# A change to a kernel

A Trainium2 kernel in raw Bass. Each change is traced through the code before it is run; then its result is given, and at the end why.

## The inputs

From the reference program:

~~~python
D_MODEL = 1024
BATCH = 1
SEQ = 512
DEPTH = 2
DEC_BATCH = 8
DEC_SEQ = 16
PAST_LEN = 1024
CHUNK = 64
HEAD_DIM = 64
H_RET = 6
H_SWA = 6
KV_SWA = 2
G_SWA = H_SWA // KV_SWA
H_CA = 4
MIX_WIDTH = (H_RET + H_SWA + H_CA) * HEAD_DIM
SWA_WINDOW = 128
SWA_PREV_CHUNKS = SWA_WINDOW // CHUNK
SWA_ROWS = SWA_PREV_CHUNKS * CHUNK
CA_PREV_CHUNKS = 8
CA_ROWS = CA_PREV_CHUNKS * CHUNK
REL_CLIP = 128
N_REL = 2 * REL_CLIP + 1
D_FF = 2816
CONV_W = 3
EPS = 1e-6
ROPE_BASE = 10000.0
NEG_INF = -1e30
SPLIT_HEADS = (H_RET, H_RET, H_RET, H_RET, H_SWA, KV_SWA, KV_SWA, H_CA, H_CA, H_CA)
SPLIT_SIZES = tuple(h * HEAD_DIM for h in SPLIT_HEADS)
IN_COLS = sum(SPLIT_SIZES)
kernel_name = "hybrid_streaming_encoder_step"
_drawn_inputs = setup_inputs
def setup_inputs(seed: int = 0) -> dict:
    key = jax.random.key(seed)
    ks = jax.random.split(key, 24)
    f32 = jnp.float32
    def nrm(k, shape, scale):
        return jax.random.normal(k, shape, f32) * scale
    swa_rows = min(SWA_ROWS, PAST_LEN)
    ca_rows = min(CA_ROWS, PAST_LEN)
    return {
        "x_prompt": nrm(ks[0], (BATCH, SEQ, D_MODEL), 1.0),
        "x_sample": nrm(ks[1], (DEC_BATCH, DEC_SEQ, D_MODEL), 1.0),
        "cache_swa_k": nrm(ks[2], (DEPTH, DEC_BATCH, swa_rows, KV_SWA, HEAD_DIM), 1.0),
        "cache_swa_v": nrm(ks[3], (DEPTH, DEC_BATCH, swa_rows, KV_SWA, HEAD_DIM), 1.0),
        "cache_ca_k": nrm(ks[4], (DEPTH, DEC_BATCH, ca_rows, H_CA, HEAD_DIM), 1.0),
        "cache_ca_v": nrm(ks[5], (DEPTH, DEC_BATCH, ca_rows, H_CA, HEAD_DIM), 1.0),
        "state_ret": nrm(ks[6], (DEPTH, DEC_BATCH, H_RET, HEAD_DIM, HEAD_DIM), 1.0),
        "state_ffn_conv": nrm(ks[7], (DEPTH, DEC_BATCH, CONV_W - 1, D_FF), 1.0),
        "w_in": nrm(ks[8], (DEPTH, D_MODEL, IN_COLS), D_MODEL ** -0.5),
        "w_out": nrm(ks[9], (DEPTH, MIX_WIDTH, D_MODEL), MIX_WIDTH ** -0.5),
        "attn_sinks": nrm(ks[10], (DEPTH, H_SWA), 0.5),
        "rel_bias_table": nrm(ks[11], (DEPTH, N_REL, H_CA), 0.1),
        "norm_mix": 1.0 + nrm(ks[12], (DEPTH, D_MODEL), 0.01),
        "norm_ffn": 1.0 + nrm(ks[13], (DEPTH, D_MODEL), 0.01),
        "w_gate": nrm(ks[14], (DEPTH, D_MODEL, D_FF), D_MODEL ** -0.5),
        "w_up": nrm(ks[15], (DEPTH, D_MODEL, D_FF), D_MODEL ** -0.5),
        "conv_w": nrm(ks[16], (DEPTH, CONV_W, D_FF), CONV_W ** -0.5),
        "conv_b": nrm(ks[17], (DEPTH, D_FF), 0.01),
        "w_down": nrm(ks[18], (DEPTH, D_FF, D_MODEL), D_FF ** -0.5),
        "norm_final": 1.0 + nrm(ks[19], (D_MODEL,), 0.01),
    }
def setup_inputs(seed=0):
    import zlib
    import numpy as np
    out = dict(_drawn_inputs(seed))
    spreads = {}
    factors = {'attn_sinks': 64.0,
     'rel_bias_table': 4.815,
     'norm_mix': 3.362,
     'norm_ffn': 4.892,
     'conv_b': 7.32,
     'norm_final': 32.353}
    for name, (base, spread) in spreads.items():
        noise = np.random.default_rng([zlib.crc32(name.encode()), seed]).standard_normal(out[name].shape)
        drawn = base * np.exp(spread * noise) if base else spread * noise
        out[name] = jnp.asarray(drawn.astype(out[name].dtype))
    for name, factor in factors.items():
        out[name] = (out[name] * factor).astype(out[name].dtype)
    return out
~~~

## The kernel

This version passes the check below. Parts that the changes do not touch are left out, as marked.

~~~python
import concourse.bass as bass
from concourse import mybir
from contextlib import ExitStack
F32 = mybir.dt.float32
F32R = mybir.dt.float32r
ALU = mybir.AluOpType
ACT = mybir.ActivationFunctionType
AX = mybir.AxisListType
DEPTH, D_MODEL, D_FF, HEAD_DIM = 2, 1024, 2816, 64
SEQ, STREAMS, STEP = 512, 8, 16
P = 128
PROMPT_BLOCKS = SEQ // P
# ... lines 13 to 102 left out
    def wait(self, engine, layer, key):
        engine.wait_ge(self.sem, layer * len(self.keys) + self.place[key])
def build(nc, x_in, consts, w_in, w_out, w_gu, w_down, gains, gain_final, conv_par, sinks, sinks_rows, rel, rel_rows,
# ... lines 106 to 108 left out
    with ctx:
# ... lines 110 to 184 left out
            ROT = sb("ROT", [P, 768], scope=under)
            AR = sb("AR", [P, 2 * 768], scope=under)
        STAB = sb("STAB", [P, CA_CACHE + STEP])
        TAB = sb("TAB", [P, H_CA, CA_CACHE])
        MS = sb("MS", [P, 5, P])
        CO = sb("CO", [P, 4, P])
        with ExitStack() as under:
            QC = sb("QC", [P, STREAMS, 2, 2 * STEP], scope=under)
            ZC = sb("ZC", [P, 4, P], scope=under)
            QS = sb("QS", [P, STREAMS, SWA_ROWS], scope=under)
            PROBS = sb("PROBS", [P, 2, CA_CACHE + STEP], scope=under)
            TURNED = sb("TURNED", [P, 2, 640], scope=under)
        QKT = sb("QKT", [P, 6, FRAMES])
        PSUM = ctx.enter_context(nc.psum_tensor("PSUM", [P, 8, 512], F32))
        def const(name):
            return CONST[:, _C[name][0]:_C[name][1]]
        IDENT, ONES = const("ident"), const("ones")
        WINDOW = const("window")
        raw_loaded = [sem(f"raw_loaded{s}") for s in range(2)]
        hi_ready = [sem(f"hi_ready{s}") for s in range(2)]
        lo_ready = [sem(f"lo_ready{s}") for s in range(2)]
        unit_used = [sem(f"unit_used{s}") for s in range(2)]
        const_loaded, once_loaded, gain_loaded = sem("const_loaded"), sem("once_loaded"), sem("gain_loaded")
        SP_X, ACT_X = (2, 3, 5, 7), (1, 4, 6)
        x_loaded = [sem(f"x_loaded{k}") for k in range(KT)]
        sinks_loaded = sem("sinks_loaded")
        ONCE = 16 * 2
        turned_loaded = sem("turned_loaded")
        states_loaded, rel_loaded, rel_rows_loaded = sem("states_loaded"), sem("rel_loaded"), sem("rel_rows_loaded")
        swa_loaded, swa_values_loaded = sem("swa_loaded"), sem("swa_values_loaded")
        cak_loaded = [sem(f"cak_loaded{s}") for s in range(2)]
        cav_loaded = [sem(f"cav_loaded{s}") for s in range(2)]
        hist_loaded = sem("hist_loaded")
        copied, attention_stored, tails_stored, y_stored = (sem("copied"), sem("attention_stored"),
                                                            sem("tails_stored"), sem("y_stored"))
        STORES = 4
        state_stored = sem("state_stored")
        NORMS = ("mix", "ffn")
        squares_step = signal("squares_step", [(n, k) for n in NORMS for k in range(2 * KT - 1)])
        column_sums = signal("column_sums", NORMS)
        head_zeros, head_square, head_added = sem("head_zeros"), sem("head_square"), sem("head_added")
        root_ready = signal("root_ready", NORMS)
        rstd_ready = signal("rstd_ready", ("mix columns", "mix", "ffn"))
        normed_hi = signal("normed_hi", [(n, k) for n in NORMS for k in range(KT)])
        normed_lo = signal("normed_lo", [(n, k) for n in NORMS for k in range(KT)])
        residual = sem("residual")
        RESIDUALS = KT * (1 + FFN_HALVES)
        grouped = signal("grouped", [(g, b) for g in range(GROUPS) for b in range(SAMPLE)])
        token_ready = signal("token_ready", [(g, b) for g in range(GROUPS) for b in range(BLOCKS)])
        in_copied = signal("in_copied", range(FEATURES))
        turned = signal("turned", range(BLOCKS))
        qk_ready = signal("qk_ready", range(BLOCKS))
        rotary_step = signal("rotary_step", [(b, s) for b in range(BLOCKS) for s in range(5)])
        zeroed = signal("zeroed", ["retention", "queries", "swa queries", "new rows"])
        jobs, taker = [], {}
        def job(key, engine):
            jobs.append(key)
            taker[key] = engine
        def score_jobs(unit):
            kind, i = unit
            if kind == "swa":
                return [("swa scores", i, kv, g) for g in (0, 2) for kv in range(KV_SWA)]
            if kind == "ca":
                return [("ca scores", i, h) for h in range(H_CA if i else 2)]
            if kind == "swa sample":
                return [("swas scores", a) for a in range(3)]
            return [("cas scores", i, a) for a in range(2)]
        def turn_jobs(unit):
            kind, i = unit
            if kind == "swa":
                return [("swa turn", i, g) for g in range(G_SWA)]
            if kind == "ca":
                return [("ca turn", i, h) for h in range(H_CA if i else 1)]
            if kind == "swa sample":
                return [("swas turn", a) for a in range(4)]
            return [("cas turn", i, a) for a in range(2)]
        def out_jobs(unit):
            kind, i = unit
            if kind == "swa sample":
                return [("swas out", a) for a in range(2)]
# ... lines 265 to 272 stand in the diff
        for u in ATT_UNITS[:2]:
            for k in score_jobs(u):
                job(k, "dve")
        for n in range(-1, len(ATT_UNITS)):
            for u in ATT_UNITS[n + 1:n + 2]:
                for k in turn_jobs(u):
                    job(k, "act")
            for u in ATT_UNITS[n + 3:n + 4]:
                for k in score_jobs(u):
                    job(k, "act" if u[0] == "swa sample" else "dve")
            for u in ATT_UNITS[n + 1:n + 2]:
                for k in repeat_jobs(u):
                    job(k, "act")
            if n == len(ATT_UNITS) - 1:
                for b in range(BLOCKS):
                    job(("mix", b), "dve")
            for u in ATT_UNITS[max(n, 0):n + 1]:
                for k in out_jobs(u):
                    job(k, "dve")
            if n == CAS_BACK:
                job(("cas back",), "dve")
        MIXED_PARTS = [("swa", 0), ("swa", 1), ("sample", 0), ("ca", 0), ("ca", 1)]
        REPEATED = [u for u in ATT_UNITS if repeat_jobs(u)]
        order = {k: n for n, k in enumerate(jobs)}
        FIRST_BANK = (OUT_BANK - len(jobs)) % 8
        att_done = signal("att_done", jobs)
        out_dve = signal("out_dve", [k for k in jobs if taker[k] == "dve"])
        out_act = signal("out_act", [k for k in jobs if taker[k] == "act"])
        mixed_hi = signal("mixed_hi", list(range(BLOCKS)) + MIXED_PARTS)
        mixed_lo = signal("mixed_lo", MIXED_PARTS)
        RET_STEPS = [[("scores", 0)]]
        for b in range(PROMPT_BLOCKS):
            RET_STEPS.append([("state", b), ("out", b), ("scores", b + 1)])
        RET_STEPS += [[("out", SAMPLE), ("sample state", 0)], [("sample state", 1), ("sample state", 2)], []]
        def ret_slots(b):
            return slice(RET_OUT, RET_OUT + 3) if b < SAMPLE else slice(RET_Q, RET_Q + 3)
        RET_JOBS = [k for step in RET_STEPS for k in step]
        RET_BANK = {"scores": 4, "state": 2, "out": 3}
        SAMPLE_STATE_BANK = (2, 6, 7)
        ret_done = signal("ret_done", RET_JOBS)
        ret_dve = signal("ret_dve", [("scores", 0)] + [k for b in range(PROMPT_BLOCKS)
                                                       for k in (("state", b), ("scores", b + 1))]
                         + [("sample state", a) for a in range(3)])
        ret_act = signal("ret_act", [("out", b) for b in range(BLOCKS)])
        def ret_bank(key):
            kind, i = key
            if kind == "scores":
                return PSUM[:, 4:6, 0:384]
            return PSUM[:, SAMPLE_STATE_BANK[i] if kind == "sample state" else RET_BANK[kind], :]
        def taken(key):
            return {"dve": out_dve, "act": out_act}[taker[key]]
        def bank(key, width=512):
            return PSUM[:, (order[key] + FIRST_BANK) % 8, 0:width]
        sinks_negated = sem("sinks_negated")
        def score_parts(u):
            return 2 if u[0] == "swa" or u[0] == "ca" and u[1] else 1
        row_max = signal("row_max", [(u, part) for u in ATT_UNITS if u[0] != "swa" for part in range(score_parts(u))])
        shift_ready = signal("shift_ready", [(u, part) for u in ATT_UNITS if u[0].startswith("swa")
                                             for part in range(score_parts(u))])
        EXPS = {"swa": H_SWA, "ca": H_CA, "swa sample": 0, "ca sample": 3}
        exp_done = signal("exp_done", [(u, h) for u in ATT_UNITS for h in range(EXPS[u[0]])])
        sink_diff = signal("sink_diff", [u for u in ATT_UNITS if u[0] == "swa"])
        sink_exp = signal("sink_exp", [u for u in ATT_UNITS if u[0].startswith("swa")])
        denominator = signal("denominator", [u for u in ATT_UNITS if u[0] != "ca"])
        inverse = signal("inverse", ATT_UNITS)
        inverted = signal("inverted", REPEATED)
        probs_scaled = signal("probs_scaled", [u for u in ATT_UNITS if u[0] == "swa sample"])
        state_sum = signal("state_sum", list(range(PROMPT_BLOCKS)) + [("s", a) for a in range(3)])
        ret_stat = signal("ret_stat", [(b, s) for b in range(BLOCKS) for s in range(5)]
                          + ["variance", "inverse"])
        ret_scaled, ret_gated = signal("ret_scaled", ["scaled"]), signal("ret_gated", ["gated"])
        ret_root = signal("ret_root", ["root"])
        states_zeroed = signal("states_zeroed", ["states"])
        window_added = signal("window_added", ["window"])
        spread_q = signal("spread_q", ["queries"])
        spread_k = signal("spread_k", range(H_RET))
        queries_spread = signal("queries_spread", ["ca", "swa"])
        pool_passed, sync_passed = sem("pool_passed"), sem("sync_passed")
        pads_zeroed, hist_placed = sem("pads_zeroed"), sem("hist_placed")
        gate_copied = sem("gate_copied")
# ... lines 353 to 490 left out
        def mixed_part(x, part):
            kind, pair = part
# ... lines 493 to 497 left out
        def mixed_source(part):
            kind, pair = part
# ... lines 500 to 518 left out
        def _(sp):
# ... lines 520 to 530 left out
            for l in range(DEPTH):
# ... lines 532 to 551 left out
                def load_keys(r):
                    att_done.wait(sp, l, ("cas scores", r - 1, 1))
                    for b2 in range(2):
                        sp.dma_start(CAK[:, b2, :, :], ca_kt[l, 2 * r + b2]).then_inc(cak_loaded[b2], 16)
                def load_values(r):
                    att_done.wait(sp, l, ("cas out", r - 1))
# ... lines 558 to 604 left out
        def _(pool):
# ... lines 606 to 650 left out
            for l in range(DEPTH):
# ... lines 652 to 678 left out
                att_done.wait(pool, l, ("cas out", 3))
# ... lines 680 to 755 left out
        def _(act):
# ... lines 757 to 798 left out
            def exps(l, u):
# ... lines 800 to 810 left out
                elif kind == "ca":
# ... lines 812 to 843 left out
            def take_turns(l, u):
                kind, i = u
                for m, k in enumerate(turn_jobs(u)):
                    att_done.wait(act, l, k)
                    if kind == "swa":
                        count, _ = swa_keys(i)
                        src = bank(k).rearrange("p (h n) -> p h n", h=2)[:, :, P * (2 - count):]
                        dst = PTS[:, 512 * m:512 * (m + 1)].rearrange("p (h n) -> p h n", h=2)[:, :, P * (2 - count):]
                    elif kind == "ca":
                        w = P * (i + 1) * (1 if i else H_CA)
                        src, dst = bank(k, w), ca_turned(i)[:, w * m:w * (m + 1)]
                    elif kind == "swa sample":
                        src, dst = bank(k, 4 * SWA_ROWS), PTS[:, 4 * SWA_ROWS * m:4 * SWA_ROWS * (m + 1)]
                    else:
                        w = P if m else 512
                        src, dst = bank(k, w), TURNED[:, i % 2, 512 * m:512 * m + w]
                    out_act.done(nc.scalar.activation(dst, src, ACT.Copy), k)
            def take_repeat(l, u):
                for k in repeat_jobs(u):
                    n = G_SWA if u[0] == "swa" else H_CA // 2
                    att_done.wait(act, l, k)
                    out_act.done(nc.scalar.activation(repeated(u)[:, 0:n, :], bank(k, P * n)
                                                      .rearrange("p (s n) -> p s n", s=n), ACT.Copy), k)
            act.dma_start(GAIN[:, :, :, :], gains).then_inc(gain_loaded, 16)
            act.dma_start(X[:, 0, :], x_in[:, 0, :]).then_inc(x_loaded[0], 16)
            for k in ACT_X:
                act.dma_start(X[:, k, :], x_in[:, k, :]).then_inc(x_loaded[k], 16)
            act.wait_ge(head_zeros, 1)
            nc.scalar.activation(MEAN[:, 0:1], MS[:, 0, 0:1], ACT.Copy)
            def head_squares(tiles):
                for k in tiles:
                    act.wait_ge(residual, k + 1)
                    nc.scalar.activation(F[:, k, :], X[:, k, :], ACT.Square).then_inc(head_square, 1)
            act.wait_ge(gain_loaded, 16)
            norm_hi(0, "mix", 0, KT, [0])
            hi(0, 0)
            norm_hi(0, "mix", 0, KT, [1])
            head_squares(range(3))
            hi(0, 1)
            norm_hi(0, "mix", 0, KT, range(2, 4))
            act.dma_start(CONST[:, :], consts).then_inc(const_loaded, 16)
            norm_hi(0, "mix", 0, KT, range(4, KT))
            head_squares(range(3, 5))
            act.dma_start(SINK[:, :, :], bass.AP(tensor=sinks.tensor, offset=sinks.offset,
                                                 ap=[[0, P], [1, DEPTH * H_SWA]])).then_inc(sinks_loaded, 16)
            act.dma_start(SINKR[0:SWA_ROWS, :], sinks_rows).then_inc(sinks_loaded, 16)
            act.dma_start(GAINF[:, :], gain_final).then_inc(once_loaded, 16)
            act.dma_start(CONVP[:, :, :, :], conv_par).then_inc(once_loaded, 16)
            for l in range(DEPTH):
                for n in range(2, IN_UNITS):
                    hi(l, n, width=unit_width(n))
                    if l == 0 and n == 2:
                        head_squares(range(5, KT - 1))
                    if n == 4:
                        act.wait_ge(const_loaded, 16)
                        norm(l, "mix")
                        rstd_ready.wait(act, l, "mix columns")
                    for g in range(GROUPS):
                        if n == GROUP_UNIT[g] + KT // SLABS:
                            take_group(l, g)
                    f = n - 2 - FEATURE_UNIT
                    if n == FEATURE_UNIT + 1:
                        take_qk(l, 0)
                    if 1 <= f <= BLOCKS:
                        take_retention(l, f - 1)
                    if 0 <= f < PROMPT_BLOCKS:
                        take_qk(l, f + 1)
                for u in ATT_UNITS[:2]:
                    exps(l, u)
                ret_stat.wait(act, l, "variance")
                ret_root.done(nc.scalar.activation(VAR[:, :, :], VAR[:, :, :], ACT.Sqrt), "root")
                for n, u in enumerate(ATT_UNITS):
                    take_turns(l, u)
                    if n and n + 1 != SWA_SAMPLE:
                        for v in ATT_UNITS[n + 1:n + 2]:
                            exps(l, v)
                    if n + 2 == SWA_SAMPLE:
                        exps(l, ATT_UNITS[n + 2])
                    take_repeat(l, u)
                    if n == OUT_WEIGHTS:
                        for m in range(2):
                            hi(l, OUT_UNIT + m)
                for b in range(BLOCKS):
                    att_done.wait(act, l, ("mix", b))
                    src = bank(("mix", b), 3 * P).rearrange("p (t n) -> p t n", t=3)
# ... lines 929 to 935 stand in the diff
                act.wait_ge(once_loaded, ONCE)
                for m in range(2, KT + 1):
                    hi(l, OUT_UNIT + m)
                    if m > 2:
                        norm_hi(l, "ffn", 1, l * RESIDUALS + 2 * KT, [m - 3])
                product_wait(act, l, OUT_UNIT + KT - 1)
                norm_hi(l, "ffn", 1, l * RESIDUALS + 2 * KT, range(EARLY, KT))
                hi(l, FFN_UNIT + 1)
                norm(l, "ffn")
                def block_round(t, name):
                    if name[0] == "a":
                        act.wait_ge(quarters_loaded[t % 2], quarters_count(l, t))
                    else:
                        act.wait_ge(sum_done, sum_count(l, t, name))
                    g, q, h = run_index(t, name), ring_slot(t, name), t // FF_HALF
                    if g >= RING:
                        act.wait_ge(block_used, block_count(l, t, name) - RING)
                    elif q < RING - 1:
                        n = (DOWN_UNIT, KT - 1) if h else (FFN_UNIT, PLAIN - 1)
                        product_wait(act, l, n[0] + q // 2, n[1])
                    elif h:
                        act.wait_ge(block_used, slot_left(l, 0, (q,)))
                    nc.scalar.activation(block_slot(t, name)[0], block_source(t, name), ACT.Copy).then_inc(block_hi, 1)
                def frame_round(name):
                    step = {"b11": 3, "b12": 3, "b21": KT - 1, "b22": KT - 1}.get(name, name)
                    act.wait_ge(frame_step, frame_count(l, step, FRAME_STEPS))
                    if name[0] == "t":
                        product_wait(act, l, FFN_UNIT + 1, PLAIN - 1)
                    out = B12H[:, :, :] if name == "b12" else frame_part(name)[0]
                    nc.scalar.activation(out, frame_source(name), ACT.Copy).then_inc(frame_hi, 1)
                def tap(t):
                    n = l * FF_TILES + t
                    act.wait_ge(hist_placed, n + 1)
                    act.wait_ge(product_done, CREDIT + 2 * n)
                    act.wait_ge(gate_copied, CREDIT + 2 * n + 2)
                    nc.scalar.activation(CT[:, :], GP[:, 2:], ACT.Copy, scale=conv_par_of(l, t)(2)).then_inc(tap_done, 1)
                def gelu(t):
                    act.wait_ge(conv_step, CREDIT + 2 * (l * FF_TILES + t) + 2)
                    nc.scalar.activation(CT[:, :], CT[:, :], ACT.Gelu_apprx_tanh, bias=conv_par_of(l, t)(3))\
                        .then_inc(gelu_done, 1)
                def y_round(t):
                    if t == FF_HALF:
                        product_wait(act, l, DOWN_UNIT + 1, KT - 1)
                    act.wait_ge(product_done, CREDIT + 2 * (l * FF_TILES + t) + 2)
                    nc.scalar.activation(YH[:, t % FF_HALF, :], YT[:, :], ACT.Copy).then_inc(y_hi, 1)
                def take_first(t):
                    act.wait_ge(block_used, block_count(l, t, "a11"))
                    act.wait_ge(folded, 4 * folded_before(l, t))
                    act.wait_ge(up_copied, CREDIT + l * FF_TILES + PLAIN)
                    nc.scalar.activation(RS[:, 0:HALF], block_bank("a11"), ACT.Copy).then_inc(first_taken, 1)
                def take_gate_rows(t):
                    n = l * FF_TILES + t
                    act.wait_ge(block_used, block_count(l, t, "a22"))
                    act.wait_ge(conv_step, CREDIT + 2 * n)
                    act.wait_ge(tails_kept, CREDIT + 2 * n)
                    for a in range(2):
                        for out, src in zip(gate_rows(a), gate_parts(a, PSUM[:, a, 0:HALF])):
                            last = nc.scalar.activation(out, src, ACT.Copy)
                        last.then_inc(gate_copied, 1)
                def take_up_rows(t):
                    n = l * FF_TILES + t
                    act.wait_ge(block_used, block_count(l, t, "a12"))
                    act.wait_ge(product_done, CREDIT + 2 * n)
                    act.wait_ge(up_copied, CREDIT + n)
                    nc.scalar.activation(halves(UT[:, :]), PSUM[:, 2:4, 0:HALF], ACT.Copy).then_inc(up_copied, 1)
                def down_round(j, h, m):
                    if m == 0:
                        act.wait_ge(block_used, slot_left(l, h, (2 * j, 2 * j + 1)))
                    if m and h == FFN_HALVES - 1 and l == DEPTH - 1:
                        n = DOWN_UNIT + j
                        act.wait_ge(raw_loaded[n % 2], 16 * unit_use(l, n, FFN_EXTRA + m) + 16)
                        act.wait_ge(block_used, block_count(l, *LAYER_BLOCKS[-1]))
                        nc.scalar.activation(kept_weights(m, j)[0], RAW[:, n % 2, 0:DOWN_SPLIT[j] * P], ACT.Copy)\
                            .then_inc(hi_ready[n % 2], 1)
                        return
                    hi(l, DOWN_UNIT + j, h * FFN_EXTRA + m, DOWN_SPLIT[j] * P)
                hi(l, FFN_UNIT + 2, 0)
                tap(0)
                hi(l, FFN_UNIT + 3, 0)
                gelu(0)
# ... lines 1016 to 1116 left out
        def _(dve):
# ... lines 1118 to 1142 left out
            def take(l, key, instruction):
                return out_dve.done(instruction, key)
# ... lines 1145 to 1262 left out
            def place_ca_queries(l):
# ... lines 1264 to 1269 left out
                queries_spread.done(last, "ca")
# ... lines 1271 to 1281 left out
            def take_scores(l, u):
                kind, i = u
                if kind == "swa":
                    count, w0 = swa_keys(i)
                    scores = PS[:, :].rearrange("p (h n) -> p h n", h=H_SWA)[:, :, w0:]
                    for part, (g, first, end) in enumerate(((0, 0, 4), (2, 4, 6))):
# ... lines 1288 to 1296 left out
                        out_dve.wait(dve, l, k)
                        shift = small(u, "shift", 6)[:, first:end]
                        shift_ready.done(nc.vector.scalar_tensor_tensor(
                            out=shift, in0=shift, scalar=-1.0, in1=NSINK[:, bass.ds(l, 1), first:end]
                            .rearrange("p a h -> p (a h)"), op0=ALU.mult, op1=ALU.min), (u, part))
# ... lines 1302 to 1305 left out
                elif kind == "ca":
# ... lines 1307 to 1309 left out
                    for h, k in enumerate(score_jobs(u)):
# ... lines 1311 to 1316 left out
                        if h % 2:
                            first, end = (h - 1, h + 1) if i else (0, H_CA)
                            shift = small(u, "shift", 4)[:, first:end]
                            out_dve.wait(dve, l, k)
# ... lines 1321 to 1333 left out
                else:
                    p, top = sample_probs(i), small(u, "shift", 8)
                    for a, k in enumerate(score_jobs(u)):
                        att_done.wait(dve, l, k)
                        cols = slice(CA_CACHE, CA_WIDTH) if a else slice(0, CA_CACHE)
                        if a:
                            out_dve.wait(dve, l, score_jobs(u)[0])
                        take(l, k, biased_scores(p[:, cols], bank(k, STEP if a else CA_CACHE), STAB[:, cols],
                                                 top[:, 1 + a:2 + a], top[:, 1:2] if a else LOWEST))
                    out_dve.wait(dve, l, score_jobs(u)[-1])
                    row_max.done(nc.vector.tensor_scalar(top[:, 0:1], top[:, 2:3], -1.0, None, ALU.mult), (u, 0))
            def finish_probs(l, u):
# ... lines 1346 to 1354 left out
                if u in REPEATED[3:]:
                    out_dve.wait(dve, l, out_jobs(REPEATED[REPEATED.index(u) - 3])[0])
# ... lines 1357 to 1362 left out
                elif kind == "ca":
# ... lines 1364 to 1384 left out
            def take_out(l, u):
                kind, i = u
                for a, k in enumerate(out_jobs(u)):
                    att_done.wait(dve, l, k)
                    if kind in ("swa", "ca"):
# ... lines 1390 to 1413 left out
            for l in range(DEPTH):
# ... lines 1415 to 1437 left out
                for n, u in enumerate(ATT_UNITS):
# ... lines 1439 to 1458 left out
                    if n == CAS_BACK:
                        att_done.wait(dve, l, ("cas back",))
                        for h2 in range(2):
                            rows = slice(64 * h2, 64 * h2 + 64)
                            src = bank(("cas back",)).rearrange("p (b a h t) -> p h a b t", b=STREAMS, a=2, h=2)[rows, h2]
                            last = nc.vector.tensor_copy(MS[rows, 3:5, :].rearrange("p a (b t) -> p a b t", t=STEP), src)
                        take(l, ("cas back",), last)
                for part in MIXED_PARTS:
                    mixed_hi.wait(dve, l, part)
                    mixed_lo.done(nc.vector.tensor_tensor(mixed_part(XNL, part), mixed_source(part),
                                                          mixed_part(XNH, part).bitcast(F32), ALU.subtract), part)
# ... lines 1470 to 1761 left out
        def _(pe):
# ... lines 1763 to 1935 left out
            def scores(l, u):
# ... lines 1937 to 1952 left out
                for a, key in enumerate(score_jobs(u)):
                    free_bank(l, key)
                    if kind == "ca":
# ... lines 1956 to 1969 left out
                    else:
                        for b2 in range(2):
                            b = 2 * i + b2
                            if a == 0:
                                queries_spread.wait(pe, l, "ca")
# ... lines 1975 to 1981 left out
            def turns(l, u):
                kind, i = u
                for a, key in enumerate(turn_jobs(u)):
# ... lines 1985 to 1992 left out
                    elif kind == "ca":
# ... lines 1994 to 2017 left out
            def outs(l, u):
                kind, i = u
                for a, key in enumerate(out_jobs(u)):
# ... lines 2021 to 2031 left out
                    elif kind == "ca":
# ... lines 2033 to 2071 left out
            for l in range(DEPTH):
# ... lines 2073 to 2090 left out
                for n, u in enumerate(ATT_UNITS):
# ... lines 2092 to 2100 left out
                    if n == CAS_BACK:
                        free_bank(l, ("cas back",))
                        out_dve.wait(pe, l, ("cas out", 3))
                        for i in range(4):
                            last = nc.tensor.transpose(bank(("cas back",))[:, P * i:P * (i + 1)], CO[:, i, :], IDENT)
                        att_done.done(last, ("cas back",))
                def mixed_ready(k):
                    if k == 0:
                        out_dve.wait(pe, l, ("mix", SAMPLE))
                    elif k == 3:
                        mixed_lo.wait(pe, l, ("sample", 0))
                    elif k == 3 + G_SWA:
                        mixed_lo.wait(pe, l, ("ca", 1))
# ... lines 2114 to 2288 left out
    L, S = DEPTH, STREAMS
# ... lines 2290 to 2386 left out
~~~

## The check

Each version is built for the chip and then run in the instruction-level simulator with its race detector on. The run must end, and the outputs must be finite and agree with the reference within bounds. A version can fail by a data race, a semaphore race, a deadlock, NaN or inf, wrong values, a read of memory that it has not written, or a refusal by the build. The simulator fills memory that was never written with NaN and refuses most reads of bytes that still belong to an earlier tile.

## Change 1, to the kernel above

~~~diff
--- before.py
+++ after.py
@@ -265,8 +265,8 @@
             return [({"swa": "swa out", "ca": "ca out", "ca sample": "cas out"}[kind], i)]
         def repeat_jobs(unit):
             return [("repeat", *unit)] if unit[0] in ("swa", "ca") else []
-        ATT_UNITS = [("ca sample", 0), ("ca", 0), ("ca sample", 1), ("swa", 1), ("ca sample", 2), ("swa", 2), ("ca sample", 3),
-                     ("swa sample", 0), ("ca", 2), ("swa", 3), ("ca", 3), ("swa", 0), ("ca", 1)]
+        ATT_UNITS = [("ca sample", 0), ("ca", 0), ("ca sample", 1), ("swa", 1), ("ca sample", 2), ("swa", 2), ("ca", 2),
+                     ("swa sample", 0), ("ca", 3), ("swa", 3), ("ca sample", 3), ("swa", 0), ("ca", 1)]
         OUT_WEIGHTS = 9
         CAS_BACK = ATT_UNITS.index(("ca sample", 3)) + 2
         SWA_SAMPLE = ATT_UNITS.index(("swa sample", 0))
@@ -929,7 +929,9 @@
                     mixed_hi.done(nc.scalar.activation(mixed_cols(XNH, b, 0, 3), src, ACT.Copy), b)
                 att_done.wait(act, l, out_jobs(ATT_UNITS[-1])[-1])
                 for part in MIXED_PARTS:
-                    if part[0] != "sample":
+                    if part[0] == "sample":
+                        out_dve.wait(act, l, ("cas back",))
+                    else:
                         out_dve.wait(act, l, out_jobs((part[0], 1 if part[0] == "ca" else 0))[0])
                     mixed_hi.done(nc.scalar.activation(mixed_part(XNH, part), mixed_source(part), ACT.Copy), part)
                 act.wait_ge(state_stored, 16 * (l + 1))
~~~

### Trace

1. Hunks.
 - `ATT_UNITS`: position 6 changes from ("ca sample",3) to ("ca",2), 8 from ("ca",2) to ("ca",3), and 10 from ("ca",3) to ("ca sample",3). This affects `jobs`, PSUM banks, `REPEATED`, `CAS_BACK` and signals keyed by units.
 - ACT, `MIXED_PARTS`: the sample part now waits `out_dve` for ("cas back",). It touches MS (read) and XNH (written).

2. Constants derived from the list. `SWA_SAMPLE` stays 7. `CAS_BACK` was 6+2=8 and is now 10+2=12. The list has 13 entries, so n reaches 12: does the block still run? Yes, in the last trip of the job list, the DVE loop and the PE loop. In the job list, trip 12 adds five mix jobs, ("ca out",1), then ("cas back",). PE and DVE print their "cas back" blocks at the end of the trip. Lines 1439 to 1458 and 2092 to 2100 are left out, so the placement of mix and outs inside the trip is not visible.

3. Banks. The job multiset is unchanged, so `len(jobs)` and `FIRST_BANK` are unchanged. Does the moved job get a bank in use? Counting back from the end: cas back, ca out 1, mix 4 to 0, swa out 0, repeat ca 1. Cas back takes bank OUT_BANK-1, eight after repeat ca 1. ACT takes that repeat in `take_repeat(l, u)` at n=12, before its mix copies, so `free_bank` can be met. The body of `free_bank` is left out.

4. Banks at the tail. Modulo 8, OUT_BANK to OUT_BANK+7 now hold swa out 0, mix 0 to 4, ca out 1, cas back; formerly repeat ca 1, swa out 0, mix 0 to 4, ca out 1. Can the output product overwrite an unread bank? `mixed_ready(0)` waits `out_dve` for mix 4, which also covers swa out 0 by DVE's job order. At k=6 the wait for `mixed_lo` ("ca",1) follows DVE's take of cas back. Only banks +6 and +7 depend on that later wait; the product's bank order is left out. Nothing printed shows an early use.

5. Deadlock through the added wait. ACT reaches the sample part after all five mix copies and after `att_done` for ("ca out",1). DVE's cas back needs PE's transposes; PE needs `("cas out", 3)`, from trip 10, and the bank freed in step 3. None needs a mixed part from ACT: DVE waits `mixed_hi` for parts only after its loop. No cycle appears.

6. MS data. DVE writes `MS[rows, 3:5, :]` in the cas back block; ACT reads the sample source. The old ACT wait on ("ca out",1) would no longer cover it, since PE issues cas back afterwards. The new wait names the last of two copies, and the count is raised by DVE's completion. The first copy is earlier in DVE's FIFO queue, and swa sample rows are taken in earlier trips. DVE's own later read sits behind `mixed_hi`. Closed for MS.

7. Order of takes on ACT. For index 7, the scores are listed at n=4 between turns(5) and repeat(5). ACT at n=5 runs `take_turns`, `exps(ATT_UNITS[6])`, `exps(ATT_UNITS[7])`, `take_repeat`: the same order. At n=6 the unit is now ca 2, which has a repeat; job trip n=5 lists turns(6), then repeat(6), and ACT follows it.

8. Buffer reuse. Swa units stay at 3, 5, 9, 11 and swa sample at 7. Ca goes from 1, 8, 10, 12 to 1, 6, 8, 12, minimum distance still 2. Ca sample goes from 0, 2, 4, 6 to 0, 2, 4, 10, so `TURNED[:, i % 2]` only gains slack. Turns of unit n+1 follow outs of n-1 in job order, which suits distance 2. The new neighbour pair is ca 2 before swa sample; swa sample before ca already existed. The addresses of `ca_turned` and `small` are left out.

9. `REPEATED` slots. `finish_probs` waits for the unit three back: ca 2 on ca 0, ca 3 on swa 1, swa 3 on swa 2, swa 0 on ca 2, ca 1 on ca 3. By position: 6 on 1, 8 on 3, 9 on 5, 11 on 6, 12 on 8. All are taken earlier, so no cycle.

10. Late cas 3. `load_keys(3)` and `load_values(3)` wait on cas 2, unmoved. Pool's `att_done.wait(pool, l, ("cas out", 3))` now passes in trip 10 rather than 6. ACT at n=9 needs output weights; whether their loading hangs behind that Pool wait lies in omitted lines. Both orders concern work already behind cas 2 on SP as printed.

11. Forecast: the riskiest access is ACT's read of MS[3:5], closed by `out_dve.wait(act, l, ("cas back",))`. The printed lines point to a pass; the residual risks are Pool's later wait and hidden tail-bank reuse.

Verdict before the run: it passes the check (chance of passing: 73 in 100).

### Result

The version passed the check. It also gave the right result on a Trainium2 chip.

## Why change 1 passed

A near version failed with a data race:

~~~text
RaceCondition: Single-core race (core 0)
WRITE(MS) without proper synchronization with prior op READ(MS) which is Activation instruction #213, but this WRITE is only synchronized with Activation instructions through #210.
Prior Instruction I-1653 : ACT Activation out=[dt.float32r@XNH_set+2176:[[5120, 128], [640, 5], [1, 128]]] in=[dt.float32@MS_set:[[640, 128], [1, 640]], 0, 1, 0] func=ActivationFunctionType.Copy  update:S[mixed_hi]++1
Current Instruction I-4232 : DVE TensorCopy wait:S[att_done]>=106 out=[dt.float32@MS_set+384:[[640, 64], [1, 256]]] in=[dt.float32@PSUM_set+1536:[[4096, 64], [32, 2], [64, 8], [1, 16]]] 
~~~

From that version to this one:

~~~diff
--- before.py
+++ after.py
@@ -930,5 +930,7 @@
                 att_done.wait(act, l, out_jobs(ATT_UNITS[-1])[-1])
                 for part in MIXED_PARTS:
-                    if part[0] != "sample":
+                    if part[0] == "sample":
+                        out_dve.wait(act, l, ("cas back",))
+                    else:
                         out_dve.wait(act, l, out_jobs((part[0], 1 if part[0] == "ca" else 0))[0])
                     mixed_hi.done(nc.scalar.activation(mixed_part(XNH, part), mixed_source(part), ACT.Copy), part)
~~~

The change puts `("cas back",)` in trip 12 (`CAS_BACK` = 10 + 2), as the last of the jobs. The riskiest place is ACT's read of all of MS for part `("sample", 0)`, because DVE's cas back copies fill `MS[rows, 3:5, :]`.

In the kernel before the change, cas back stood in trip 8. ACT handles the two swa parts first, and its wait on `out_dve` for `("swa out", 0)` (trip 11) then implied that DVE had done cas back. With the new order `("swa out", 0)` precedes cas back, and so does the job `("ca out", 1)`, whose `att_done` ACT awaits. Neither orders the read.

The added `out_dve.wait(act, l, ("cas back",))` does. The near version lacks only that line. Its message names ACT's I-1653 reading 640 MS columns and DVE's I-4232 writing 256 from column 384, tiles 3 and 4. Its wait `att_done>=106` matches cas back as the last of 106 jobs in layer 0.

The deciding rule, from the code and the message, is that a wait on a counted signal covers only what precedes that count. No cycle arises: the cas back block as printed waits for no mixed part. The chip result was also right.

The trace in hindsight. Step 6 decided it: it names the MS read and the wait that orders it. It cites only the `("ca out",1)` wait as the old cover and passes over `out_dve` for `("swa out", 0)`, which the old order put after cas back.

Step 4 is false in "Only banks +6 and +7 depend on that later wait". The `k == 3` wait for `mixed_lo` of `("sample", 0)` already follows DVE's unit loop, cas back included, so those two banks need no wait at k = 6.

The bank order and the `REPEATED` pairs recount correctly. Steps 3, 4, 8 and 10 rest partly on omitted lines; step 10's close on SP's order is a guess. The pass settles its hang doubt and the tail-bank doubt for this run.

To carry over. When units of a schedule are reordered, recheck each consumer that relied on a counted wait for a different, later job: if the producer now comes after that job, the consumer needs some other order behind the producer, for example a wait on the producer itself or on a job that its engine does after it.
